# A change to a kernel

A Trainium2 kernel in raw Bass. Each change is traced through the code before it is run; then its result is given, and at the end why.

## The inputs

From the reference program:

~~~python
D_MODEL = 1024
BATCH = 1
SEQ = 512
DEPTH = 2
DEC_BATCH = 8
DEC_SEQ = 4
PAST_LEN = 512
PAGE_SIZE = 128
N_MIXERS = 2
N_ATTN_LAYERS = (DEPTH + 1) // 2
N_REC_LAYERS = DEPTH // 2
N_HEADS = 16
HEAD_DIM = D_MODEL // N_HEADS
KV_GROUPS = 2
HEADS_PER_GROUP = N_HEADS // KV_GROUPS
CMP_BLOCK = 32
CMP_STRIDE = 16
CMP_HIDDEN = 256
SEL_BLOCK = 64
SEL_TOPK = 16
WINDOW = 512
Q_BLOCK = 64
NSA_Q_COLS = N_HEADS * HEAD_DIM
NSA_KV_COLS = 6 * KV_GROUPS * HEAD_DIM
NSA_IN_COLS = NSA_Q_COLS + NSA_KV_COLS + 3 * N_HEADS
ATTN_SCALE = HEAD_DIM ** -0.5
FORCE_SCORE = 1e6
NEG_INF = -1e30
D_RNN = D_MODEL
RG_BLOCKS = 4
RG_BLOCK_DIM = D_RNN // RG_BLOCKS
RG_CONV = 4
RG_C = 8.0
D_FF = 3 * D_MODEL
FFN_CONV = 3
D_PLE = 256
ALPHA = (2 * DEPTH) ** 0.25
BETA = (8 * DEPTH) ** -0.25
LN_EPS = 1e-5
kernel_name = 'nsa_rglru_convffn_hybrid_step'
~~~

The reference program's inputs, by name, type and shape:

~~~text
x_prompt: float32 [1, 512, 1024]
x_sample: float32 [8, 4, 1024]
cache_nsa_kv: float32 [1, 40, 128, 4, 2, 64]
cache_nsa_win: float32 [1, 8, 512, 2, 2, 64]
state_rglru_h: float32 [1, 8, 1024]
state_rglru_conv: float32 [1, 8, 3, 1024]
state_ffn_conv: float32 [2, 8, 2, 6144]
page_table: int32 [8, 4]
p_prompt: float32 [2, 1, 512, 256]
p_sample: float32 [2, 8, 4, 256]
nsa_w_in: float32 [1, 1024, 1840]
nsa_w_out: float32 [1, 1024, 1024]
nsa_cmp_pe: float32 [1, 2, 32, 64]
nsa_cmp_w1: float32 [1, 2, 32, 64, 256]
nsa_cmp_b1: float32 [1, 2, 256]
nsa_cmp_w2: float32 [1, 2, 256, 64]
rg_w_in: float32 [1, 1024, 2048]
rg_conv_w: float32 [1, 4, 1024]
rg_conv_b: float32 [1, 1024]
rg_gate_a_w: float32 [1, 4, 256, 256]
rg_gate_a_b: float32 [1, 1024]
rg_gate_x_w: float32 [1, 4, 256, 256]
rg_gate_x_b: float32 [1, 1024]
rg_lambda: float32 [1, 1024]
rg_w_out: float32 [1, 1024, 1024]
ffn_w_up: float32 [2, 1024, 6144]
ffn_conv_w: float32 [2, 3, 6144]
ffn_conv_b: float32 [2, 6144]
ffn_w_down: float32 [2, 3072, 1024]
ln_mix_g: float32 [2, 1024]
ln_mix_b: float32 [2, 1024]
ln_ffn_g: float32 [2, 1024]
ln_ffn_b: float32 [2, 1024]
ple_w_proj: float32 [2, 256, 1024]
ple_w_gate: float32 [2, 1024, 1024]
~~~

## The kernel

This version passes the check below. Parts that the changes do not touch are left out, as marked.

~~~python
from contextlib import ExitStack
import numpy as np
import concourse.bass as bass
from concourse import mybir
F32 = mybir.dt.float32
F32R = mybir.dt.float32r
BF16 = mybir.dt.bfloat16
I32 = mybir.dt.int32
ALU = mybir.AluOpType
ACT = mybir.ActivationFunctionType
AX_X = mybir.AxisListType.X
P = 128
D = 1024
KT = D // P
SEQ = 512
NB, NS = 8, 4
HALF = 272
HP = 256
TOK = 2 * HALF
# ... lines 20 to 22 left out
NJ = 8
PAGES = 4
NC = 31
SCALE = HD ** -0.5
NEG = -1e30
ALPHA = 4 ** 0.25
EPS = 1e-5
FT = 24
THIRD = 8
CH = KT * P
OPW = 4624
# ... lines 34 to 42 stand in the diff
    taker, pair, bank, last_user = [], [], [], []
    piece, load_after, slot_of, turn_of, load_order = [], [], [], [], []
    turns, slot_freed = [0] * 4, [None] * 4
    where, piece_at = {}, {}
# ... lines 47 to 53 left out
    def new_piece(kind, at):
        piece.append((kind, at))
# ... lines 56 to 60 left out
    def item(who, p, its_banks, pieces):
        o = len(taker)
        taker.append(who)
        pair.append(p)
        bank.append(its_banks)
        for c in pieces:
            last_user[c] = o
        return o
    def plain(name, tiles, takers, chunks_of, pair_of=None):
# ... lines 70 to 72 left out
        for _ in range(n_chunks):
# ... lines 74 to 78 left out
        for n in range(tiles):
            p = pair_of(n) if pair_of else len(taker) % 2
            item(takers(n), p, (2 * p, 2 * p + 1), [base + c for c in chunks_of(n)])
    def crossed(name):
        first_piece[name], first_item[name] = len(piece), len(taker)
        for d in range(2):
            slots = (2, 3, next_slot(), next_slot())
            c = [chunk(slot) for slot in slots]
            if d == 0:
                load_order[-2:-2] = c[0:2]
                load_order.extend(c[2:4])
# ... lines 90 to 108 stand in the diff
    plain("w_out", 8, lambda n: "dve", one)
    for layer in (0, 1):
        if layer == 1:
# ... lines 112 to 117 left out
        for t in range(3):
            plain(f"up{layer}{t}", 16, lambda n: "act", one, lambda n: (1, 0, 2, 3)[n % 4])
            if t in CROSSED:
# ... lines 121 to 127 left out
    before = [sorted({x for b in bank[o] for x in [max((x for x in range(o) if b in bank[x]), default=None)] if x is not None})
              for o in range(len(bank))]
# ... lines 130 to 132 left out
 SLOT_OF, TURN_OF, WHERE, PIECE_AT) = plan()
N_CHUNKS, N_PIECES = len(SLOT_OF), len(PIECE)
RAWS, SLOTS, AHEAD = 2, 4, 3
def taken(o):
    return TAKER[o], sum(1 for t in TAKER[:o + 1] if t == TAKER[o])
# ... lines 138 to 150 left out
def build(nc, a, outs):
    ctx = ExitStack()
    with ctx:
        def sb(name, cols, dt=F32, parts=P):
            return ctx.enter_context(nc.sbuf_tensor(name, [parts, cols], dt))
        def sem(name):
            return ctx.enter_context(nc.semaphore(name))
# ... lines 158 to 160 left out
        HI, LO = sb("HI", SLOTS * CH, F32R), sb("LO", SLOTS * CH, F32R)
# ... lines 162 to 164 left out
        GL_AT = X_AT - 4 * OPW
        GH_AT = GL_AT - 4 * OPW
# ... lines 167 to 188 left out
        (CACHE, VM, KS, QS, KC, GT, GS, _, KT4, KR, XPR, VH_), at = carve(0, sizes)
        (_, W2, HPR, AT, _, GTC, _, HS), _ = carve(at, [128, 256, 128, 578, 30, TOK, 0, 1024])
# ... lines 191 to 199 left out
        (PB,), _ = carve(at, [2048])
# ... lines 201 to 213 left out
        LATER = [nc.alloc_sbuf_tensor_at(f"LATER{e}", [P, 96], F32, offset=GH_AT - 4 * 256 + 384 * e)[:, :] for e in range(2)]
# ... lines 215 to 219 left out
        (PP, SQ, RS, LT), at_ln = carve(0, [KT * TOK, 2 * TOK, TOK, 2 * TOK])
        at_taps = NA - (9 * U + 3 * HALF + 48 * 34)
        (EXT, CV, G1, PR_EVEN, ST, CS), _ = carve(at_taps, [4 * U, 4 * U, U, 3 * HALF, 48 * 16, 48 * 18])
        (MP, _, DELTA, PRAW), _ = carve(at_ln, [TOK, TOK, TOK, 2 * TOK])
        XS2 = over("XS2", ARENA_AT, at_ln + TOK, TOK)
        BLOCK, TRIO = 4 * P, 3 * HALF
        (TF, PR_ODD, SUMS, MORE), at_end = carve(4 * TRIO, [4 * TRIO, TOK, 2 * BLOCK, 2 * CH])
# ... lines 227 to 235 stand in the diff
        (REC, RR, VV, REXT, RCV, RTM, LAST), _ = carve(0, [KT * TOK, KT * TOK, KT * TOK, 2 * UR, UR, 2 * TOK, 8 * 36])
        GB = nc.alloc_sbuf_tensor_at("GB", [P, KT * TOK], F32, offset=GL_AT)[:, :]
        def t3(ap, n=KT):
            return ap.rearrange("p (k t) -> p k t", k=n)
        X3, PP3, REC3, RR3, VV3, GB3 = t3(X[:, :]), t3(PP), t3(REC), t3(RR), t3(VV), t3(GB)
        XH3, XL3 = t3(XH[:, 0:KT * TOK]), t3(XL[:, 0:KT * TOK])
        GH3, GL3 = t3(GH[:, 0:KT * TOK]), t3(GL[:, 0:KT * TOK])
        OPERANDS = ((XH, XL, XH3, XL3), (GH, GL, GH3, GL3))
# ... lines 244 to 254 left out
        def product_halves(p):
            if p % 2:
                return halves(PR_ODD)
            return PR_EVEN.rearrange("p (s t) -> p s t", s=3)[:, 0:3:2, :]
        def banks(o):
            b = 2 * PAIR[o]
            return PS[:, b:b + 2, 0:HALF]
# ... lines 262 to 268 stand in the diff
        act_chain, dve_chain, pool_chain = sem("act_chain"), sem("dve_chain"), sem("pool_chain")
        phase_end = sem("phase_end")
        x_back = sem("x_back")
# ... lines 272 to 296 left out
        delta_ready, x_biased = sem("delta_ready"), sem("x_biased")
# ... lines 298 to 302 left out
        prod_done = sem("prod_done")
# ... lines 304 to 313 left out
        PROD0 = (2, 2 + 24 + 8 + 2)
# ... lines 315 to 396 left out
            def did(self, ins):
                self.n += 1
                ins.then_inc(self.s, 1)
            def sync(self):
                self.eng.wait_ge(self.s, self.n)
        def wait_taken(eng, o):
            who, n = taken(o)
            eng.wait_ge(act_took if who == "act" else dve_took, n)
        def up_item(layer, m):
            return O0[f"up{layer}{m // 16}"] + m % 16
        def down_item(layer, t, n):
            return O0[f"down{layer}{t}"] + n
        def product_item(layer, t, d, step, q):
            return WHERE[f"down{layer}{t}", d, step, q]
        def product_piece(layer, t, d, step, q):
            return PIECE_AT[f"down{layer}{t}", d, step, q]
        def product_bank(o):
# ... lines 414 to 423 stand in the diff
            return FIRST_BLOCK[n]
        def at_phase(eng, n):
            eng.wait_ge(phase_end, 3 * n)
            if n == 1:
                eng.wait_ge(tr_done, 2)
            elif n == 2:
                eng.wait_ge(ot_done, 2)
            elif n == 3:
                eng.wait_ge(tile_done, O0["rec"])
        def landed(eng, c):
            eng.wait_ge(raw_landed[SLOT_OF[c]], 16 * TURN_OF[c])
        def nth(c):
            return sum(1 for kind, _ in PIECE[:c + 1] if kind == PIECE[c][0])
        def split_source(c):
            kind, at = PIECE[c]
            return SUMS if kind == "sums" else RAW_HOME[SLOT_OF[at]]
        def split_hi(act, c):
            kind, at = PIECE[c]
# ... lines 442 to 444 left out
            elif kind == "main":
                act.wait_ge(s4_summed, nth(c))
            elif kind == "sums":
                act.wait_ge(s1_summed, 2 * nth(c))
            else:
                act.wait_ge(s3_summed, nth(c))
            if c >= SLOTS:
                act.wait_ge(tile_done, LAST_USER[c - SLOTS] + 1)
            nc.scalar.activation(HI[:, s * CH:(s + 1) * CH], split_source(c), ACT.Copy).then_inc(hi_ready, 1)
        def split_lo(dve, c):
            s = c % SLOTS
            dve.wait_ge(hi_ready, c + 1)
            nc.vector.tensor_tensor(LO[:, s * CH:(s + 1) * CH], split_source(c),
                                    HI[:, s * CH:(s + 1) * CH].bitcast(F32), ALU.subtract).then_inc(lo_ready, 1)
        class Splits:
            def __init__(self, eng, fn):
                self.eng, self.fn, self.c, self.cap = eng, fn, 0, N_PIECES
            def after(self, o, more=0):
                self.upto(min((USED_UP[o] if o >= 0 else 0) + AHEAD + more, self.cap))
            def upto(self, c):
                while self.c < c:
                    if self.c < N_PIECES:
                        self.fn(self.eng, self.c)
                    self.c += 1
        block = ctx.enter_context(nc.Block())
        @block.sync
        def _(sp):
            W = a["w_stream"]
            def load(c):
                sp.dma_start(RAW_HOME[SLOT_OF[c]], W[c * P:(c + 1) * P, :]).then_inc(raw_landed[SLOT_OF[c]], 16)
# ... lines 475 to 479 left out
            for c in LOAD_ORDER[RAWS:]:
                if LOAD_AFTER[c] is not None:
                    sp.wait_ge(lo_ready, LOAD_AFTER[c] + 1)
# ... lines 483 to 506 left out
        def _(pool):
# ... lines 508 to 555 left out
            pool.wait_ge(act_took, 7)
            gsc = a["gate_scratch"]
            with nc.allow_non_contiguous_dma(reason="48 gates per sampled token, 4 bytes each"):
                for h in range(2):
                    for bs in range(4 * NS):
                        rows = gsc[h].rearrange("(b j s) r -> b s j r", b=4, j=NJ)[bs // NS, bs % NS]
                        pool.dma_start(rows, GTC[0:48, h * HALF + HP + bs:h * HALF + HP + bs + 1]).then_inc(gate_dma, 16)
# ... lines 563 to 594 left out
            def tail(layer, ph):
# ... lines 596 to 599 left out
                def first_tap(t, n):
# ... lines 601 to 610 left out
                    pool.wait_ge(prod_done, 8 * t + (PROD0[layer] + n // 2 - 1))
                    g.tensor_copy(CS[:, 144 * t + 18 * f:144 * t + 18 * f + 2], e[:, SEQ:SEQ + 2]).then_inc(pool_chain, 1)
                    g.tensor_copy(CS[:, 144 * t + 18 * f + 2:144 * t + 18 * f + 18].rearrange("p (b c) -> p b c", b=NB),
# ... lines 614 to 693 stand in the diff
                chain.n += 2 * 48
                chain.sync()
                pool.dma_start(outs["ffn_conv"][layer], CS[:, :]).then_inc(out_dma, 16)
# ... lines 697 to 708 left out
        def _(act):
# ... lines 710 to 737 left out
            for n in range(15):
                act.wait_ge(tile_done, n + 1)
# ... lines 740 to 749 left out
                elif n == 6:
                    s.activation(halves(GTC[0:48, :]), o[0:48, :, :], ACT.Sigmoid).then_inc(act_took, 1)
                else:
# ... lines 753 to 755 left out
                    chain.did(s.activation(QF[:, j, :].rearrange("p (h t) -> p h t", h=2), o[:, :, 0:HP], ACT.Copy,
                                           scale=SCALE))
# ... lines 758 to 773 left out
            def q_hi(at):
                for j in range(at, at + 4, 2):
                    for gg in range(2):
                        rows = slice(64 * gg, 64 * gg + 64)
# ... lines 778 to 888 left out
            def sample_exps(v):
                u = 64 + v
                nm, _, sm, _ = maxima(v)
# ... lines 892 to 929 left out
            def centred(idx, o0, layer=None):
                def part(k):
# ... lines 932 to 935 left out
                    if layer is not None:
                        s.activation(with_params(OPERANDS[1 - layer][0])[:, k, :, 0:HALF], halves(X3[:, k, :]), ACT.Copy,
                                     scale=par(f"ln_mg{layer}", k)).then_inc(dg_hi, 1)
                    s.activation(SQ8[k], X3[:, k, :], ACT.Square).then_inc(sq_ready, 1)
                for k in range(KT):
                    if k == 7:
                        part(7)
                    act.wait_ge(tile_done, o0 + k + 1)
                    splits.after(o0 + k)
                    if k == 2:
                        act.wait_ge(shift_done, idx + 1)
                        s.activation(halves(MP), PS[:, 4:6, 0:HALF], ACT.Copy, scale=4.0).then_inc(shift_took, 1)
# ... lines 948 to 954 left out
            def root(idx):
                act.wait_ge(v_ready, idx + 1)
                s.activation(RS, LT[:, 0:TOK], ACT.Abs_reciprocal_sqrt).then_inc(r0_ready, 1)
# ... lines 958 to 960 left out
            def tail(layer):
                if layer == 0:
                    s.activation(SMALL[:, 508:509], SMALL[:, 1:2], ACT.Copy).then_inc(mid_hi, 1)
                ah, _, ah3, _ = OPERANDS[layer]
                _, _, bh3, _ = OPERANDS[1 - layer]
                up0 = up_item(layer, 0)
                nb = 48 * layer
                def tap_source(m):
# ... lines 969 to 971 left out
                    act.wait_ge(tile_done, o + 1)
# ... lines 973 to 980 left out
                    s.activation(es[:, :, :, 2:6], src[:, :, HP:HALF].rearrange("p h (b s) -> p h b s", b=4),
                                 ACT.Identity, bias=bias).then_inc(act_took, 1)
                def gelu(p):
                    n = 2 * (p % 8)
                    act.wait_ge(ext_free, EXT0[layer] + 2 * p + 1)
                    act.wait_ge(prod_done, PROD0[layer] + p)
                    s.activation(G1[:, 0:UO], CV[:, (n % 4) * U:(n % 4) * U + UO], ACT.Gelu_apprx_tanh).then_inc(gelu_done, 1)
                def product_hi(p):
                    act.wait_ge(prod_done, PROD0[layer] + p + 1)
                    if p // 8 in CROSSED and p % 2 == 0:
                        act.wait_ge(t1_sum, 4 * crossed_before(layer, p // 8) + p % 8 // 2 + 1)
                        s.activation(bh3[:, p % 8, :], PR_EVEN[:, 0:TOK], ACT.Copy).then_inc(mid_hi, 1)
                    else:
                        s.activation(halves(bh3[:, p % 8, :]), product_halves(p), ACT.Copy).then_inc(mid_hi, 1)
                def operand_hi(t, j):
# ... lines 996 to 1006 stand in the diff
                splits.after(up0)
                tap_source(0)
# ... lines 1009 to 1020 left out
                for t in range(3):
                    for n in range(16):
# ... lines 1023 to 1025 left out
                        if t == 0 and n < 9:
                            act.wait_ge(tile_done, o + 1)
# ... lines 1028 to 1032 left out
                        if t == 0:
                            if n == 6:
                                gelu(1)
                                product_hi(1)
                            else:
                                if n in highs:
                                    product_hi(highs[n])
# ... lines 1040 to 1042 left out
                            if n >= 12:
                                for k in (2 * n - 24, 2 * n - 23):
                                    act.wait_ge(in_lo, IN_COUNT[f"ln1_{layer}"] + k + 1)
                                    s.activation(X3[:, k, :], X3[:, k, :], ACT.Identity, bias=par(f"ln_mb{layer}", k)).then_inc(x_biased, 1)
                        elif n == 15:
                            pass
                        elif n % 2:
# ... lines 1050 to 1070 stand in the diff
                idx = 2 * layer + 1
                centred(idx, down_item(layer, 2, 0))
                def proj(k):
                    o = O0[f"proj{layer}"] + k
                    act.wait_ge(tile_done, o + 1)
# ... lines 1076 to 1079 left out
                    s.activation(halves(PP3[:, k, :]), banks(o), ACT.Copy).then_inc(act_took, 1)
# ... lines 1081 to 1095 left out
                for k in range(KT):
                    o = O0[f"gate{layer}"] + k
                    if layer == 1 and k == 7:
                        act.wait_ge(y_ready, 14)
                        act.wait_ge(last_half, 1)
                        s.activation(LT[:, TOK:TOK + HALF], banks(o)[:, 0, :], ACT.Sigmoid).then_inc(last_gate, 1)
                        act.wait_ge(tile_done, o + 1)
                        s.activation(LT[:, TOK + HALF:2 * TOK], banks(o)[:, 1, :], ACT.Sigmoid).then_inc(act_took, 1)
                        continue
                    act.wait_ge(tile_done, o + 1)
                    if k >= 2:
                        act.wait_ge(y_ready, 8 * layer + k - 1)
                    s.activation(halves(LT[:, (k % 2) * TOK:(k % 2 + 1) * TOK]), banks(o), ACT.Sigmoid)\
                        .then_inc(act_took, 1)
                    splits.after(o)
                    if layer == 0:
                        act.wait_ge(y_ready, k + 1)
                        s.activation(XH3[:, k, :], X3[:, k, :], ACT.Copy).then_inc(in_hi, 1)
                        if k == 3:
                            act.wait_ge(lam_ready, 1)
                            s.activation(SMALL[:, 40:48], SMALL[:, 40:48], ACT.Exp, scale=-1.0).then_inc(sp_ready, 1)
# ... lines 1117 to 1119 left out
            for n in range(8):
                o = O0["rec"] + n
                act.wait_ge(tile_done, o + 1)
# ... lines 1123 to 1201 left out
        def _(dve):
# ... lines 1203 to 1251 left out
            def q_lo(at):
                for j in range(at, at + 4, 2):
                    for gg in range(2):
                        dve.wait_ge(q_split, j + gg + 1)
                        rows, other = slice(64 * gg, 64 * gg + 64), slice(64 - 64 * gg, 128 - 64 * gg)
# ... lines 1257 to 1279 left out
            for n in range(8):
# ... lines 1281 to 1283 left out
                if n % 2:
# ... lines 1285 to 1288 left out
                    rows = lambda ap: ap.rearrange("p (r c) -> p r c", c=32)
# ... lines 1290 to 1305 left out
                if n == 3:
                    q_lo(0)
                    dve.wait_ge(w2_took, 1)
                    for gg in range(2):
                        rows = slice(64 * gg, 64 * gg + 64)
# ... lines 1311 to 1321 left out
                if n == 5:
                    dve.wait_ge(qk_hi, 4)
                    for gg in range(2):
                        rows = slice(64 * gg, 64 * gg + 64)
# ... lines 1326 to 1430 left out
            def sample_max(x):
                u = 64 + x
                nm, nm2, _, _ = maxima(x)
# ... lines 1434 to 1458 left out
            def sample_scales(x):
                _, _, sums, sc = maxima(x)
# ... lines 1461 to 1468 left out
            def sample_sum(x):
                hb, gg = x // 2, x % 2
                _, _, _, sc = maxima(x)
# ... lines 1472 to 1518 left out
            def residual(o, k, scale):
                dve.wait_ge(tile_done, o + 1)
                dve.wait_ge(dve_took, taken(o)[1] - 1)
                v.scalar_tensor_tensor(out=halves(X3[:, k, :]), in0=halves(X3[:, k, :]), scalar=scale,
                                       in1=banks(o), op0=ALU.mult, op1=ALU.add).then_inc(dve_took, 1)
# ... lines 1524 to 1658 left out
            def tail(layer):
                _, _, ah3, al3 = OPERANDS[layer]
                ah, al = OPERANDS[layer][0:2]
                _, _, bh3, bl3 = OPERANDS[1 - layer]
# ... lines 1663 to 1720 left out
                def product(p):
# ... lines 1722 to 1727 left out
                    if p >= 2:
                        thirds = crossed_before(layer, (p - 2) // 8) + ((p - 2) // 8 in CROSSED)
                        pairs = 4 * thirds - (3 - (p - 2) % 8 // 2 if (p - 2) // 8 in CROSSED else 0)
                        dve.wait_ge(t_sum, 3 * pairs)
                    chain.did(v.tensor_tensor(out[:, :, 0:HP], G1[:, 0:SEQ].rearrange("p (h t) -> p h t", h=2),
                                              cv[:, 0:SEQ].rearrange("p (h t) -> p h t", h=2), ALU.mult))
                    v.tensor_tensor(out[:, :, HP:HALF].rearrange("p h (b s) -> p h b s", b=4),
                                    seqs(G1), seqs(CV[:, (n % 4) * U:(n % 4 + 1) * U]), ALU.mult).then_inc(prod_done, 1)
                def product_lo(p):
                    dve.wait_ge(mid_hi, MID_COUNT[f"ffn{layer}"] + p + 1)
                    dve.wait_ge(prod_done, PROD0[layer] + p + 1)
                    if p // 8 in CROSSED and p % 2 == 0:
                        sub_lo(bl3[:, p % 8, :], PR_EVEN[:, 0:TOK], bh3[:, p % 8, :], mid_lo)
                    else:
                        sub_lo(halves(bl3[:, p % 8, :]), product_halves(p), halves(bh3[:, p % 8, :]), mid_lo)
                def operand_lo(t, j):
# ... lines 1744 to 1792 stand in the diff
                            splits.after(up0 + lead[n])
                        taps(16 * t + n)
                        if n == 15 and t in CROSSED:
# ... lines 1796 to 1824 stand in the diff
                centred(idx, down_item(layer, 2, 0), 1.0)
                for k in range(2):
# ... lines 1827 to 1858 left out
                for k in range(KT):
                    o = O0[f"gate{layer}"] + k
                    lt = LT[:, (k % 2) * TOK:(k % 2 + 1) * TOK]
                    if layer == 1 and k == 7:
                        for h, (gate, at, done) in enumerate(((last_gate, 1, y_half), (act_took, taken(o)[1], y_ready))):
# ... lines 1864 to 1866 left out
                            v.scalar_tensor_tensor(out=half(X3[:, k, :], h), in0=half(X3[:, k, :], h),
                                                   scalar=par(f"ln_fb{layer}", k), in1=half(PP3[:, k, :], h),
                                                   op0=ALU.add, op1=ALU.add).then_inc(done, 1)
                        continue
                    dve.wait_ge(act_took, taken(o)[1])
# ... lines 1872 to 1897 left out
            for n in range(8):
# ... lines 1899 to 1916 left out
                for h in range(2):
                    rows = RCV[:, SEQ + 3 + 28 * h:SEQ + 31 + 28 * h].rearrange("p (b c) -> p b c", b=4)[:, :, 0:4]
# ... lines 1919 to 2018 left out
        def _(pe):
            mm, tr = nc.tensor.matmul, nc.tensor.transpose
# ... lines 2021 to 2066 left out
            for n in range(8):
# ... lines 2068 to 2074 left out
                for m in range(8):
                    for w, parts in ((wt(HI, c, m), (h_, l_)), (wt(LO, c, m), (h_,))):
                        for x in parts:
                            first, last = m == 0 and x is h_ and len(parts) == 2, m == 7 and len(parts) == 1
# ... lines 2079 to 2196 left out
            def other_scores(x):
                hb, gg = x // 2, x % 2
                rows = slice(64 * gg, 64 * gg + 64)
# ... lines 2200 to 2331 left out
            def tail(layer):
# ... lines 2333 to 2335 left out
                def operand(step, j):
                    if step in ("p1", "p2", "p3", "p5"):
                        h = 1 if step in ("p3", "p5") else 0
                        at = slice(h * HALF, (h + 1) * HALF)
                        k = 2 * j + (1 if step in ("p2", "p3") else 0)
                        return bh3[:, k, at], bl3[:, k, at]
                    at = j * TRIO + {"p6": 0, "p7": 1, "p4": 2}[step] * HALF
                    return TH[:, at:at + HALF], TL[:, at:at + HALF]
                def one_product(t, d, step, q, js=range(4)):
                    o, c = product_item(layer, t, d, step, q), product_piece(layer, t, d, step, q)
                    if js[0] == 0:
                        ready(o, c)
                    for j in js:
                        if step in ("p1", "p2", "p3", "p5"):
                            pe.wait_ge(mid_lo, 8 * t + mid0 + 2 * j + (2 if step in ("p2", "p3") else 1))
                        else:
                            pe.wait_ge(t_lo, 4 * crossed_before(layer, t) + j + 1)
                        at = (c % SLOTS) * CH + (q * BLOCK + j * P if step == "p5" else
# ... lines 2354 to 2362 stand in the diff
                for t in range(3):
                    up = O0[f"up{layer}{t}"], C0[f"up{layer}{t}"]
                    for n in range(16):
# ... lines 2366 to 2368 left out
                        elif m == 3:
# ... lines 2370 to 2376 left out
                    if t in CROSSED:
                        one_product(t, 0, "p1", 0)
                        one_product(t, 0, "p1", 1)
# ... lines 2380 to 2387 stand in the diff
                        continue
                    o0, c0 = O0[f"down{layer}{t}"], C0[f"down{layer}{t}"]
                    for n, ks in ((0, range(7)), (1, range(4)), (0, (7,)), (1, range(4, 8))):
# ... lines 2391 to 2554 left out
~~~

## The check

Each version is built for the chip and then run in the instruction-level simulator with its race detector on. The run must end, and the outputs must be finite and agree with the reference within bounds. A version can fail by a data race, a semaphore race, a deadlock, NaN or inf, wrong values, a read of memory that it has not written, or a refusal by the build. The simulator fills memory that was never written with NaN and refuses most reads of bytes that still belong to an earlier tile.

## Change 1, to the kernel above

~~~diff
--- before.py
+++ after.py
@@ -34,9 +34,13 @@
 OPR = OPW // 8
 CUT = 288
 IN_TILES = ["kcmp", "vcmp", "ksel", "vsel", "kwin", "vwin", "gate"] + ["q"] * 8
-CROSSED = (0, 1)
-STEPS = (("p1", 0), ("p1", 1), ("p2", 0), ("p2", 1), ("p3", 0), ("p3", 1), ("p5", 0), ("p5", 1),
-         ("p6", 0), ("p6", 1), ("p7", 0), ("p4", 0), ("p7", 1), ("p4", 1))
+CROSSED = (1,)
+STEPS = (("p1", 0), ("p1", 1), ("p2", 0), ("p2", 1), ("p5", 0), ("p5", 1), ("p6", 0), ("p6", 1),
+         ("p3", 0), ("p7", 0), ("p7", 1), ("p3", 1), ("p4", 0), ("p4", 1))
+SUM_OF = {"p1": 0, "p6": 0, "p7": 0, "p4": 0, "p2": 1, "p5": 2, "p3": 2}
+OPENS = ("p1", "p2", "p5")
+SUM_BANKS = (((2, 3), (0, 1), (4, 5)), ((6, 7), (0, 1), (2, 3)))
+INTO = {"p1": (0, 0), "p2": (0, 0), "p5": (1, 1), "p6": (0, 1), "p3": (0, 1), "p7": (1, 1), "p4": (1, 0)}
 PIECE_OF = {"p1": "first", "p2": "first", "p3": "main", "p6": "main", "p5": "sums", "p7": "lower", "p4": "lower"}
 def plan():
     first_piece, first_item, first_chunk = {}, {}, {}
@@ -90,19 +94,18 @@
             else:
                 load_order.extend((c[0], c[2], c[1], c[3]))
             at = {}
-            for kind, pairs in (("first", (0, 1)), ("main", (0, 1)), ("sums", (None,)), ("lower", (0, 1))):
+            for kind, pairs in (("first", (0, 1)), ("sums", (None,)), ("main", (0, 1)), ("lower", (0, 1))):
                 for q in pairs:
                     at[kind, q] = new_piece(kind, None if q is None else c[2 * q + (kind == "lower")])
                     if kind == "main":
                         slot_freed[slots[2 * q]] = at[kind, q]
                     elif kind == "lower":
                         slot_freed[slots[2 * q + 1]] = at[kind, q]
-            for i, (step, q) in enumerate(STEPS):
+            for step, q in STEPS:
                 kind = PIECE_OF[step]
                 x = at[kind, None if kind == "sums" else q]
                 piece_at[name, d, step, q] = x
-                where[name, d, step, q] = item("act" if step == "p1" else "dve", None,
-                                               ((2, 3, 0, 1, 4, 5, 6, 7)[(14 * d + i) % 8],), [x])
+                where[name, d, step, q] = item("dve", None, (SUM_BANKS[d][SUM_OF[step]][q],), [x])
     one = lambda n: [n]
     plain("w_in", 15, lambda n: "act", one)
     plain("cmp", 8, lambda n: "dve" if n % 2 else "act", one)
@@ -227,9 +230,6 @@
         assert at_end <= at_taps, (at_end, at_taps)
         TH, TL = over("TH", ARENA_AT, 0, 4 * TRIO), over("TL", ARENA_AT, 4 * TRIO, 4 * TRIO)
         RAW_HOME = [RAW[:, 0:CH], RAW[:, CH:2 * CH], MORE[:, 0:CH], MORE[:, CH:2 * CH]]
-        SPARE = [nc.alloc_sbuf_tensor_at(f"SPARE{i}", [P, HALF], F32, offset=GH_AT + 4 * ((i - 2) * OPW + KT * TOK))[:, :]
-                 for i in range(4)]
-        FIRST_SUM, SECOND_SUM = (SPARE[0], SPARE[2]), (SPARE[1], SPARE[3])
         SQ8 = [PP[:, k * TOK:(k + 1) * TOK] for k in range(KT)]
         EV = (SQ[:, 0:TOK], SQ[:, TOK:2 * TOK])
         XSUM_ = LT[:, TOK:2 * TOK]
@@ -262,7 +262,7 @@
         raw_landed = [sem(f"raw_landed{i}") for i in range(4)]
         s1_summed, s2_summed, s3_summed, s4_summed = (sem("s1_summed"), sem("s2_summed"), sem("s3_summed"),
                                                       sem("s4_summed"))
-        t1_sum, t_sum, t_hi, t_lo, x_added = sem("t1_sum"), sem("t_sum"), sem("t_hi"), sem("t_lo"), sem("x_added")
+        t1_sum, t_sum, t_hi, t_lo = sem("t1_sum"), sem("t_sum"), sem("t_hi"), sem("t_lo")
         hi_ready, lo_ready = sem("hi_ready"), sem("lo_ready")
         tile_done = sem("tile_done")
         act_took, dve_took = sem("act_took"), sem("dve_took")
@@ -414,10 +414,7 @@
             return PS[:, BANK[o][0], 0:HALF]
         def x_half(k, h):
             return X3[:, k, h * HALF:(h + 1) * HALF]
-        sums_split_at = ((8, 11, 13), (5, 9, 13), (5, 9, 13))
-        X_ORDER = ((0, 0, 0), (1, 0, 0), (0, 0, 1), (1, 0, 1), (0, 1, 1), (0, 1, 0), (1, 1, 1), (1, 1, 0))
-        def x_added_by(layer, t, d, q, row, h):
-            return max(0, 8 * (2 * crossed_before(layer, t) + d) + X_ORDER.index((q, row, h)) + 1)
+        sums_split_at = (5, 9, 13)
         def crossed_before(layer, t):
             return len(CROSSED) * layer + sum(1 for x in CROSSED if x < t)
         def transposed(n):
@@ -614,80 +611,9 @@
                                   es[:, :, 4:6]).then_inc(pool_chain, 1)
                     g.tensor_scalar(cv, e[:, 0:UO], par(f"conv{layer}", col), par(f"conv{layer}", col + 3), ALU.mult, ALU.add)\
                         .then_inc(tap0_done, 1)
-                def second_less_first(t, j):
-                    done = 4 * crossed_before(layer, t) + j
-                    pool.wait_ge(prod_done, PROD0[layer] + 8 * t + 2 * j + 1)
-                    g.tensor_tensor(PR_EVEN[:, HALF:2 * HALF], PR_EVEN[:, 2 * HALF:3 * HALF], PR_EVEN[:, 0:HALF], ALU.subtract)\
-                        .then_inc(t1_sum, 1)
-                    pool.wait_ge(t1_sum, done + 1)
-                def operand_sums(t, j):
-                    done = 3 * (4 * crossed_before(layer, t) + j)
-                    at = lambda i: TF[:, j * TRIO + i * HALF:j * TRIO + (i + 1) * HALF]
-                    pool.wait_ge(prod_done, PROD0[layer] + 8 * t + 2 * j + 2)
-                    g.tensor_tensor(at(0), PR_ODD[:, HALF:TOK], PR_EVEN[:, HALF:2 * HALF], ALU.subtract).then_inc(t_sum, 1)
-                    g.tensor_tensor(at(1), PR_ODD[:, HALF:TOK], PR_EVEN[:, 2 * HALF:3 * HALF], ALU.subtract).then_inc(t_sum, 1)
-                    pool.wait_ge(t_sum, done + 1)
-                    g.tensor_tensor(at(2), at(0), PR_ODD[:, 0:HALF], ALU.subtract).then_inc(t_sum, 1)
-                def rows(t, d, q):
-                    upper = RAW_HOME[SLOT_OF[PIECE[product_piece(layer, t, d, "p1", q)][1]]]
-                    lower = RAW_HOME[SLOT_OF[PIECE[product_piece(layer, t, d, "p7", q)][1]]]
-                    return [r.rearrange("p (k e c) -> p e k c", k=4, e=2) for r in (upper, lower)]
-                def pairs_before(t, d, q):
-                    return 4 * crossed_before(layer, t) + 2 * d + q
-                def s1(t, d, q):
-                    upper, lower = rows(t, d, q)
-                    landed(pool, PIECE[product_piece(layer, t, d, "p7", q)][1])
-                    if d or t or layer:
-                        name = (layer, t, 0) if d else (layer, t - 1, 1) if t else (layer - 1, CROSSED[-1], 1)
-                        pool.wait_ge(lo_ready, product_piece(*name, "p5", 0) + 1)
-                    g.tensor_tensor(SUMS[:, q * BLOCK:(q + 1) * BLOCK].rearrange("p (k c) -> p k c", k=4), lower[:, 0], lower[:, 1],
-                                    ALU.add).then_inc(s1_summed, 1)
-                def s3(t, d, q):
-                    upper, lower = rows(t, d, q)
-                    landed(pool, PIECE[product_piece(layer, t, d, "p1", q)][1])
-                    g.tensor_tensor(lower[:, 0], upper[:, 0], lower[:, 0], ALU.subtract).then_inc(s3_summed, 1)
-                def s2(t, d, q):
-                    upper, _ = rows(t, d, q)
-                    pool.wait_ge(lo_ready, product_piece(layer, t, d, "p1", q) + 1)
-                    pool.wait_ge(s1_summed, pairs_before(t, d, q) + 1)
-                    g.tensor_tensor(upper[:, 0], SUMS[:, q * BLOCK:(q + 1) * BLOCK].rearrange("p (k c) -> p k c", k=4), upper[:, 0],
-                                    ALU.subtract).then_inc(s2_summed, 1)
-                def s4(t, d, q):
-                    upper, _ = rows(t, d, q)
-                    pool.wait_ge(s2_summed, pairs_before(t, d, q) + 1)
-                    g.tensor_tensor(upper[:, 1], upper[:, 1], upper[:, 0], ALU.subtract).then_inc(s4_summed, 1)
-                def next_sums(t):
-                    s1(t, 1, 0)
-                    s3(t, 1, 0)
-                    s2(t, 1, 0)
-                    s4(t, 1, 0)
-                    s1(t, 1, 1)
-                    s3(t, 1, 1)
-                    s2(t, 1, 1)
-                    s4(t, 1, 1)
                 for t in range(3):
                     for n in range(16):
                         first_tap(t, n)
-                        if t not in CROSSED:
-                            continue
-                        if n % 4 == 2:
-                            second_less_first(t, n // 4)
-                        elif n and n % 4 == 0:
-                            operand_sums(t, n // 4 - 1)
-                        if n == 12:
-                            s1(t, 0, 0)
-                            s3(t, 0, 0)
-                        elif n == 13:
-                            s2(t, 0, 0)
-                            s4(t, 0, 0)
-                            s1(t, 0, 1)
-                        elif n == 14:
-                            s3(t, 0, 1)
-                            s2(t, 0, 1)
-                            s4(t, 0, 1)
-                    if t in CROSSED:
-                        operand_sums(t, 3)
-                        next_sums(t)
                     if t == CROSSED[-1]:
                         pool.wait_ge(lo_ready, product_piece(layer, t, 1, "p4", 0) + 1)
                         pool.dma_start(PRAW[:, :], a["p"][layer]).then_inc(p_landed, 16)
@@ -996,11 +922,6 @@
                     done = 4 * crossed_before(layer, t) + j
                     act.wait_ge(t_sum, 3 * done + 3)
                     s.activation(TH[:, j * TRIO:(j + 1) * TRIO], TF[:, j * TRIO:(j + 1) * TRIO], ACT.Copy).then_inc(t_hi, 1)
-                def first_product(t, d, q):
-                    o = product_item(layer, t, d, "p1", q)
-                    act.wait_ge(tile_done, o + 1)
-                    act.wait_ge(x_added, x_added_by(layer, t, d - 1, q, 1, 0))
-                    s.activation(FIRST_SUM[q], product_bank(o), ACT.Copy).then_inc(act_took, 1)
                 delta(2 * layer)
                 root(2 * layer)
                 hi = lambda k: normal_hi(2 * layer, k, ah3, in_hi, par(f"ln_mb{layer}", k))
@@ -1050,21 +971,19 @@
                             gelu(8 * t + n // 2)
                         elif n:
                             product_hi(8 * t + n // 2 - 1)
-                        if t in CROSSED and n in sums_split_at[t]:
-                            operand_hi(t, sums_split_at[t].index(n))
-                    if t not in CROSSED:
-                        product_hi(8 * t + 7)
-                        continue
-                    for d in range(2):
-                        first_product(t, d, 0)
-                        first_product(t, d, 1)
-                        if d == 0:
-                            product_hi(8 * t + 7)
-                        for step, q in STEPS[2:]:
-                            o = product_item(layer, t, d, step, q)
-                            splits.upto(IN_A_ROW[o] + SLOTS)
-                            if d == 0 and step == "p2" and q == 0:
-                                operand_hi(t, 3)
+                        if t in CROSSED and n in sums_split_at:
+                            operand_hi(t, sums_split_at.index(n))
+                    product_hi(8 * t + 7)
+                    if t in CROSSED:
+                        for d in range(2):
+                            for step, q in STEPS:
+                                splits.upto(IN_A_ROW[product_item(layer, t, d, step, q)] + SLOTS)
+                                if (d, step, q) == (0, "p1", 1):
+                                    operand_hi(t, 3)
+                    elif t < 2:
+                        for n in range(8):
+                            act.wait_ge(tile_done, down_item(layer, t, n) + 1)
+                            splits.after(down_item(layer, t, n))
                 chain.n += 48
                 act.wait_ge(p_landed, 16 * (layer + 1))
                 s.activation(ah[:, 0:2 * TOK], PRAW, ACT.Copy).then_inc(ph_ready, 1)
@@ -1744,49 +1663,60 @@
                     dve.wait_ge(t_hi, 4 * crossed_before(layer, t) + j + 1)
                     at = slice(j * TRIO, (j + 1) * TRIO)
                     sub_lo(TL[:, at], TF[:, at], TH[:, at], t_lo)
-                def into_x(t, d, q, row, h, o, last=True, sign=ALU.add):
+                def second_less_first(t, j):
+                    dve.wait_ge(prod_done, PROD0[layer] + 8 * t + 2 * j + 1)
+                    v.tensor_tensor(PR_EVEN[:, HALF:2 * HALF], PR_EVEN[:, 2 * HALF:3 * HALF], PR_EVEN[:, 0:HALF], ALU.subtract)\
+                        .then_inc(t1_sum, 1)
+                def operand_sums(t, j):
+                    at = lambda i: TF[:, j * TRIO + i * HALF:j * TRIO + (i + 1) * HALF]
+                    dve.wait_ge(prod_done, PROD0[layer] + 8 * t + 2 * j + 2)
+                    dve.wait_ge(t1_sum, 4 * crossed_before(layer, t) + j + 1)
+                    v.tensor_tensor(at(0), PR_ODD[:, HALF:TOK], PR_EVEN[:, HALF:2 * HALF], ALU.subtract).then_inc(t_sum, 1)
+                    v.tensor_tensor(at(1), PR_ODD[:, HALF:TOK], PR_EVEN[:, 2 * HALF:3 * HALF], ALU.subtract).then_inc(t_sum, 1)
+                    dve.wait_ge(t_sum, 3 * (4 * crossed_before(layer, t) + j) + 1)
+                    v.tensor_tensor(at(2), PR_ODD[:, 0:HALF], at(0), ALU.subtract).then_inc(t_sum, 1)
+                def rows(t, d, q):
+                    upper = RAW_HOME[SLOT_OF[PIECE[product_piece(layer, t, d, "p1", q)][1]]]
+                    lower = RAW_HOME[SLOT_OF[PIECE[product_piece(layer, t, d, "p7", q)][1]]]
+                    return [r.rearrange("p (k e c) -> p e k c", k=4, e=2) for r in (upper, lower)]
+                def sums_of_rows(q):
+                    return SUMS[:, q * BLOCK:(q + 1) * BLOCK].rearrange("p (k c) -> p k c", k=4)
+                def pairs_before(t, d, q):
+                    return 4 * crossed_before(layer, t) + 2 * d + q
+                def s1_s3(t, d, q):
+                    upper, lower = rows(t, d, q)
+                    landed(dve, PIECE[product_piece(layer, t, d, "p7", q)][1])
+                    if d or crossed_before(layer, t):
+                        name = (layer, t, 0) if d else (layer, CROSSED[CROSSED.index(t) - 1], 1) if t != CROSSED[0] else \
+                            (layer - 1, CROSSED[-1], 1)
+                        dve.wait_ge(lo_ready, product_piece(*name, "p5", 0) + 1)
+                    v.tensor_tensor(sums_of_rows(q), lower[:, 0], lower[:, 1], ALU.add).then_inc(s1_summed, 1)
+                    landed(dve, PIECE[product_piece(layer, t, d, "p1", q)][1])
+                    dve.wait_ge(s1_summed, pairs_before(t, d, q) + 1)
+                    v.tensor_tensor(lower[:, 0], upper[:, 0], lower[:, 0], ALU.subtract).then_inc(s3_summed, 1)
+                def s2_s4(t, d, q):
+                    upper, _ = rows(t, d, q)
+                    dve.wait_ge(lo_ready, product_piece(layer, t, d, "p1", q) + 1)
+                    dve.wait_ge(s3_summed, pairs_before(t, d, q) + 1)
+                    v.tensor_tensor(upper[:, 0], sums_of_rows(q), upper[:, 0], ALU.subtract).then_inc(s2_summed, 1)
+                    dve.wait_ge(s2_summed, pairs_before(t, d, q) + 1)
+                    v.tensor_tensor(upper[:, 1], upper[:, 1], upper[:, 0], ALU.subtract).then_inc(s4_summed, 1)
+                touched = set()
+                def one_product(t, d, step, q):
+                    o = product_item(layer, t, d, step, q)
+                    row, h = INTO[step]
                     k = 4 * d + 2 * q + row
                     if t == 0:
                         dve.wait_ge(x_biased, KT * layer + k + 1)
-                    else:
-                        dve.wait_ge(x_added, 16 * crossed_before(layer, t))
-                    ins = v.scalar_tensor_tensor(out=x_half(k, h), in0=x_half(k, h), scalar=1.0 if t else ALPHA,
-                                                 in1=product_bank(o), op0=ALU.mult, op1=sign)
-                    if last:
-                        ins.then_inc(dve_took, 1)
-                    else:
-                        chain.did(ins)
-                def one_product(t, d, step, q):
-                    o = product_item(layer, t, d, step, q)
-                    bank, a_, b_ = product_bank(o), FIRST_SUM[q], SECOND_SUM[q]
+                    scale = 1.0 if t or (k, h) in touched else ALPHA
+                    touched.add((k, h))
                     dve.wait_ge(tile_done, o + 1)
-                    if step == "p2":
-                        into_x(t, d, q, 0, 0, o)
-                    elif step == "p3":
-                        into_x(t, d, q, 0, 1, o)
-                    elif step == "p5":
-                        wait_taken(dve, product_item(layer, t, d, "p1", q))
-                        dve.wait_ge(x_added, x_added_by(layer, t, d - 1, q, 1, 1))
-                        v.tensor_tensor(b_, a_, bank, ALU.add).then_inc(dve_took, 1)
-                    elif step == "p6":
-                        wait_taken(dve, product_item(layer, t, d, "p5", q))
-                        chain.did(v.tensor_tensor(b_, b_, bank, ALU.add))
-                        dve.wait_ge(x_added, x_added_by(layer, t, d, q, 0, 0))
-                        v.tensor_tensor(a_, a_, bank, ALU.add).then_inc(dve_took, 1)
-                    elif step == "p7":
-                        into_x(t, d, q, 1, 1, o, last=False)
-                        wait_taken(dve, product_item(layer, t, d, "p6", q))
-                        v.tensor_tensor(a_, a_, bank, ALU.add).then_inc(dve_took, 1)
-                    else:
-                        into_x(t, d, q, 1, 0, o, sign=ALU.subtract)
-                def x_add(t, d, step, q):
-                    row, h, what = {"p2": (0, 0, FIRST_SUM), "p6": (0, 1, SECOND_SUM), "p7": (1, 1, SECOND_SUM),
-                                    "p4": (1, 0, FIRST_SUM)}[step]
-                    if step == "p2":
-                        wait_taken(dve, product_item(layer, t, d, "p1", q))
-                    wait_taken(dve, product_item(layer, t, d, step, q))
-                    at = x_half(4 * d + 2 * q + row, h)
-                    v.tensor_tensor(at, at, what[q], ALU.add).then_inc(x_added, 1)
+                    if (step, q) == ("p1", 0):
+                        dve.wait_ge(dve_took, taken(o)[1] - 1)
+                    elif step not in OPENS or step == "p2":
+                        wait_taken(dve, product_item(layer, t, d, {"p2": "p1", "p6": "p1", "p3": "p6", "p7": "p5", "p4": "p7"}[step], q))
+                    v.scalar_tensor_tensor(out=x_half(k, h), in0=x_half(k, h), scalar=scale, in1=product_bank(o), op0=ALU.mult,
+                                           op1=ALU.add).then_inc(dve_took, 1)
                 for t in range(3):
                     for n in range(16):
                         if t == 0 and n in lead:
@@ -1796,29 +1726,45 @@
                             product(8 * t + 7)
                         if t or n >= 9:
                             splits.after(up_item(layer, 16 * t + n), more=1 if t in CROSSED and n >= 12 else 0)
-                        if n == 15 and t in CROSSED:
-                            pass
-                        elif n % 2:
+                        if n % 2 and not (n == 15 and t in CROSSED):
                             product(8 * t + n // 2)
-                        elif n:
+                        elif n and n % 2 == 0:
                             product_lo(8 * t + n // 2 - 1)
-                        if t in CROSSED and n in sums_split_at[t]:
-                            operand_lo(t, sums_split_at[t].index(n))
+                        if t not in CROSSED:
+                            continue
+                        if n % 4 == 1:
+                            second_less_first(t, n // 4)
+                        elif n % 4 == 3:
+                            operand_sums(t, n // 4)
+                        if n in sums_split_at:
+                            operand_lo(t, sums_split_at.index(n))
+                        if n == 12:
+                            s1_s3(t, 0, 0)
+                        elif n == 14:
+                            s2_s4(t, 0, 0)
+                            s1_s3(t, 0, 1)
                     product_lo(8 * t + 7)
-                    if t not in CROSSED:
-                        continue
-                    for d in range(2):
-                        done = product_item(layer, t, d, "p1", 1)
-                        for step, q in STEPS[2:]:
-                            one_product(t, d, step, q)
-                            if step in ("p2", "p6", "p7", "p4"):
-                                x_add(t, d, step, q)
-                            splits.upto(IN_A_ROW[done] + SLOTS)
-                            done = product_item(layer, t, d, step, q)
-                            if d == 0 and step == "p3" and q == 1:
-                                operand_lo(t, 3)
-                        splits.upto(IN_A_ROW[done] + SLOTS)
-                dve.wait_ge(x_added, 16 * len(CROSSED) * (layer + 1))
+                    if t in CROSSED:
+                        s2_s4(t, 0, 1)
+                        for d in range(2):
+                            for step, q in STEPS:
+                                if (d, step, q) == (0, "p1", 1):
+                                    operand_lo(t, 3)
+                                one_product(t, d, step, q)
+                                splits.upto(IN_A_ROW[product_item(layer, t, d, step, q)] + SLOTS)
+                                if (d, step, q) == (0, "p7", 1):
+                                    s1_s3(t, 1, 0)
+                                elif (d, step, q) == (0, "p3", 1):
+                                    s2_s4(t, 1, 0)
+                                elif (d, step, q) == (0, "p4", 0):
+                                    s1_s3(t, 1, 1)
+                                elif (d, step, q) == (0, "p4", 1):
+                                    s2_s4(t, 1, 1)
+                    elif t < 2:
+                        for n in range(8):
+                            dve.wait_ge(x_biased, KT * layer + n + 1)
+                            residual(down_item(layer, t, n), n, 1.0 if t else ALPHA)
+                            splits.after(down_item(layer, t, n))
                 dve.wait_ge(ph_ready, layer + 1)
                 sub_lo(al[:, 0:2 * TOK], PRAW, ah[:, 0:2 * TOK], pl_ready)
                 idx = 2 * layer + 1
@@ -2354,9 +2300,9 @@
                                                  (2 * j + (1 if step in ("p2", "p3", "p4") else 0)) * P)
                         w = slice(at, at + P)
                         xh, xl = operand(step, j)
-                        mm(product_bank(o), HI[:, w], xh, start=j == 0, stop=False)
-                        mm(product_bank(o), HI[:, w], xl, start=False, stop=False)
-                        ins = mm(product_bank(o), LO[:, w], xh, start=False, stop=j == 3)
+                        mm(product_bank(o), HI[:, w], xh, start=j == 0 and step in OPENS, stop=False, skip_group_check=True)
+                        mm(product_bank(o), HI[:, w], xl, start=False, stop=False, skip_group_check=True)
+                        ins = mm(product_bank(o), LO[:, w], xh, start=False, stop=j == 3, skip_group_check=True)
                     if js[-1] == 3:
                         ins.then_inc(tile_done, 1)
                 pe.wait_ge(gb_ready, 2 * layer + 2)
@@ -2380,8 +2326,7 @@
                         for js in (range(3), range(3, 4)):
                             one_product(t, 0, "p2", 0, js)
                             one_product(t, 0, "p2", 1, js)
-                            one_product(t, 0, "p3", 0, js)
-                        for step, q in STEPS[5:]:
+                        for step, q in STEPS[4:]:
                             one_product(t, 0, step, q)
                         for step, q in STEPS:
                             one_product(t, 1, step, q)
~~~

### Trace

1. The diff, hunk by hunk.
 - Plan constants: `CROSSED` becomes `(1,)`, `STEPS` is reordered, and `SUM_OF`, `OPENS`, `SUM_BANKS`, `INTO` are new.
 - `plan()`: the piece order becomes first, sums, main, lower; every crossed item is taken by "dve"; banks come from `SUM_BANKS`.
 - `SPARE`, `FIRST_SUM`, `SECOND_SUM`, the semaphore `x_added` and `X_ORDER` go; `sums_split_at` is one tuple.
 - Pool: operand sums and weight sums s1 to s4 are removed; first taps stay.
 - ACT: `first_product` goes; third 0 gets a loop over plain down tiles.
 - DVE: the sums arrive, `one_product` adds a bank straight into X, and third 0 uses `residual`.
 - PE: `start` only on `OPENS` steps, `skip_group_check=True`, and p3 leaves the early group.

2. Algebra. Bank sum 0 holds p1, then p1+p6, then +p7, then +p4. Sum 2 holds p5, then p5+p3. By `INTO`, X(0,0) gets p1 and p2. X(0,1) gets p1+p6 and p5+p3. X(1,1) gets p5 and p1+p6+p7. X(1,0) gets p1+p6+p7+p4. The old code subtracted p4 with `at(2) = at(0) - PR_ODD`; the new one adds it with `PR_ODD[:, 0:HALF], at(0), ALU.subtract`. Only p4 reads column block 2, so both signs flip together and the values agree.

3. Does p6 accumulate properly? p1 has `start=j == 0 and step in OPENS`, so it clears its bank and then sets bits on all its columns. p6 has no start and adds. The Trainium skill's PSUM page says VectorE reads and writes leave the bits alone, and that a synchronised read in mid-group is allowed. p6 starts another group of `mm` calls in the same bank without clearing, as intended. Each q has its own bank, so no other start clears it.

4. Banks. d=0: sum 0 in 2,3; p2 in 0,1; sum 2 in 4,5. d=1: 6,7; 0,1; 2,3. The last up tiles n=12..15 use pairs 1,0,2,3, that is banks 2-3, 0-1, 4-5, 6-7. `before` names the latest earlier user of each bank: p6 names p1 of the same q; p5 of d=1 names p4 of d=0. The body of PE's `ready` is left out; it receives these predecessors unchanged in form. Third 0's plain tiles go through the same table.

5. Counts on `dve_took`. DVE runs `STEPS` in item order, and each `one_product` increments once. p1 no longer touches `act_took`, and `TAKER` says "dve", so `taken(o)` agrees. The plain down tiles of third 0 come earlier and increment once each in `residual`.

6. X hazards. (p1,0) waits `taken(o)[1] - 1`, so all earlier DVE takes, third 0's residuals included, are complete. p2 waits p1, p6 waits p1, p3 waits p6, p7 waits p5. X(0,1) order is p6 then p3; X(1,1) is p5 then p7. p4 is the sole writer of X(1,0). With t=1 the scale is 1.0; ALPHA is applied in third 0 after `x_biased` ≥ KT*layer+n+1. No unordered read-modify-write remains.

7. Operand sums on DVE, layer 0, t=1. n=1: product(8), then `second_less_first(1,0)` waits for product 8. n=3: product(9), then `operand_sums(1,0)` waits `prod_done`, then `t1_sum` ≥ 1, and `t_sum` ≥ 1 before at(2) reads at(0). n=5: product(10) waits `t_sum` ≥ 3, already issued. Last trip: product(14) at n=13, product(15) at n=15, then `operand_sums(1,3)`. operand_lo at 5, 9, 13 follows sums at 3, 7, 11. The fourth split runs at (p1,1) on both engines, ahead of p6, its first user. ACT's third-block read in `product_hi` waits `t1_sum`, and DVE's `product_lo(8)` waits `mid_hi` before that block is rewritten.

8. Weight sums. s1 writes SUMS from lower; s3 waits `s1_summed`; s2 waits `lo_ready` of the first piece and `s3_summed`; s4 waits s2. Each same-engine read after write has its semaphore. SUMS is rewritten only after `lo_ready` passes the previous sums piece, across layers too, via `(layer - 1, CROSSED[-1], 1)`.

9. Can DVE wait on itself here? At n=14 `splits.after(..., more=1)` comes before `s1_s3(t, 0, 1)`. The relative pieces are 0,1 first, 2 sums, 3 main0. The sums split needs `s1_summed` ≥ 2. `USED_UP` is defined in left-out lines. If it counts pieces of items up to and including n=14, the call reaches base+15+4=base+19 and asks for relative piece 2 before the second s1: a hang. If it counts those before the item, it reaches base+18, pieces 0 and 1; the sums piece falls at n=15, after both s1, and pieces 0 and 1 are in time for both s2 waits. The printed lines do not settle it, so this remains the chief risk and is not an established fault.

10. The d=1 sums. After (p7,1) the prefix used is 4, so DVE has split relative pieces up to 7 if the prefix includes the item. Lower0 (5) is split, which frees slot 3 for d=1's lower chunk; main1 (4) frees the chunk loaded before it. `s1_s3(1,1,0)` can therefore land. Its split at 7 needs main0's last user p3,0, item 8, already past.

11. PRAW spans columns 8704 to 9792 of the arena, over MORE (8096 to 10144). The Pool wait on the d=1 lower0 split covers slots 2 and 3, whose last readers are main0 and lower0. SP's guard on the first MORE load is left out.

12. Forecast: algebra, banks, take counts and chains all close. The riskiest access is the in-bank accumulation after DVE's read, closed by `before`. The open point is step 9, where a hang would appear; the placement of the calls fits the reading that works, so a pass is the narrower favourite.

Verdict before the run: it passes the check (chance of passing: 60 in 100).

### Result

The version deadlocked.

~~~text
DeadlockException: Deadlock detected!
simulate(): machine quiescent with 12 timeline(s) still parked — deadlock:
  Core 0: DVE waits for ACT, ACT waits for DVE.
  Core 0: DVE is stuck at I-7068 (TensorTensor, kernel.py:454): hi_ready (Sem112) is 73 and must be >= 74. ACT I-4009 (Activation, kernel.py:450) would add 1, but comes 1 instruction after I-4008, where ACT is stuck; 161 more instructions would add to it.
  Core 0: ACT is stuck at I-4008 (EventSemaphore, just before kernel.py:450): s1_summed (Sem104) is 1 and must be >= 2. DVE I-7078 (TensorTensor, kernel.py:1693) would add 1, but comes 6 instructions after I-7068, where DVE is stuck; 6 more instructions would add to it.
  Core 0: SP is stuck at I-490 (EventSemaphore, just before kernel.py:471): lo_ready (Sem113) is 73 and must be >= 75. DVE I-7068 (TensorTensor, kernel.py:454) would add 1, but DVE is stuck at it; 161 more instructions would add to it.
  Core 0: PE is stuck at I-14646 (Matmult, kernel.py:2303): mid_lo (Sem138) is 15 and must be >= 16. DVE I-7071 (TensorTensor, kernel.py:1126) would add 1, but comes 2 instructions after I-7068, where DVE is stuck; 65 more instructions would add to it.
  Core 0: PL is stuck at I-2182 (E
~~~

## Trying a fix

Step 9's hang: at n=14 DVE splits sums piece 73 (`hi_ready` 73, needs 74), while ACT needs `s1_summed` 2 and has 1. The second s1, I-7078, comes behind that split. It must precede it. After (p4,0) piece 80 likely repeats the slip before `s1_s3(t, 1, 1)`.

~~~diff
--- before.py
+++ after.py
@@ -1741,5 +1741,5 @@
                         if n == 12:
                             s1_s3(t, 0, 0)
-                        elif n == 14:
+                        elif n == 13:
                             s2_s4(t, 0, 0)
                             s1_s3(t, 0, 1)
@@ -1757,5 +1757,4 @@
                                 elif (d, step, q) == (0, "p3", 1):
                                     s2_s4(t, 1, 0)
-                                elif (d, step, q) == (0, "p4", 0):
                                     s1_s3(t, 1, 1)
                                 elif (d, step, q) == (0, "p4", 1):
~~~

At n=13 piece 71 is already split, so s2 can run, and both s1 precede piece 73's split. The lower chunk of q=1 likely loads after `lo_ready` 71, reached at n=12. After (p3,1) the d=1 chunks can have landed because pieces 75 to 77 are split, and piece 80 then finds `s1_summed` at 4. The unprinted load guards and `IN_A_ROW`, or a race hidden by the hang, remain the risk. Chance of passing: 77 in 100.

The patched version passed the check.

The run confirms that the reported cycle is gone; the patched version was not run on a chip. The first hunk cures it. It also moves `s2_s4(t, 0, 0)` a trip earlier, which the cycle did not ask for. The second hunk rests on the left-out `IN_A_ROW` and was not tested alone, so its need is not proven. By the same count, issuing `s1_s3(t, 1, 1)` after `one_product` of (p4,0) but before its `splits.upto` would serve as well; that order was not run.

## Why change 1 failed

The rule comes from the code: a wait on an in-order queue cannot be met by an instruction that stands behind it on that queue, even when the wait runs through another engine. In the kernel before the change, Pool computed s1, so s1 did not stand behind the splits on DVE's queue. A chip would hang too: by the Trainium skill's TensorE page, VectorE's queue is strict FIFO.

The trace in hindsight. Step 9 had the right cycle in its first reading, "base+19", but left it as one of two, and step 12 chose the other because the placement of the calls "fits the reading that works".

The body of `USED_UP` is left out, but `(USED_UP[o] if o >= 0 else 0)` points to a count that includes item o. With an exclusive count, "no item yet" and item 0 would give the same number. `more=1` then reaches exactly the `SLOTS` limit of four.

Step 10 checked only `s1_s3(1,1,0)`. Continuing its own inclusive prefix gives 6 + 4 = 10 after (p4,0). That asks for relative piece 9, the d=1 sums, before `s1_s3(t, 1, 1)` is issued. No step visited this place, and no run reached it in the old order. The patched version has neither order.

Step 7 misnames a read, without effect on the result: behind `t1_sum`, `product_hi` reads `PR_EVEN[:, 0:TOK]`, the first and the middle block, and `second_less_first` writes the middle block; the third block is not read there.

To carry over. When producer work moves onto the engine that also issues look-ahead splits, run the look-ahead count at each call, and check that every sum that a reached piece waits for was issued earlier on that same queue.
